# A change to a kernel

A Trainium2 kernel in raw Bass. Each change is traced through the code before it is run; then its result is given, and at the end why.

## The inputs

From the reference program:

~~~python
D_MODEL = 1024
BATCH = 1
SEQ = 1024
DEPTH = 1
GRID_W = 64
CTX_LEN = 256
H_A = 8
KV_A = 2
G_A = H_A // KV_A
DH_A = 64
WINDOW = 128
BLOCK = 128
BAND = BLOCK + 2 * WINDOW
H_B = 8
NOPE_B = 64
ROPE_B = 32
V_B = 64
Q_RANK = 384
KV_RANK = 256
MLA_SCALE = (NOPE_B + ROPE_B) ** -0.5
W_QA = H_A * DH_A
W_KA = KV_A * DH_A
W_VA = KV_A * DH_A
IN_WIDTHS = (W_QA, W_KA, W_VA, Q_RANK, KV_RANK, ROPE_B)
IN_DIM = sum(IN_WIDTHS)
SPLIT_POINTS = tuple(int(v) for v in np.cumsum(IN_WIDTHS)[:-1])
MIX_DIM = H_A * DH_A + H_B * V_B
N_EXPERTS = 16
CAP_FACTOR = 2
D_FF = 512
ROPE_BASE = 10000.0
EPS = 1e-6
CHUNK = 64
GDN_HEADS = 4
GDN_DK = 128
GDN_DV = 128
GDN_CONV = 4
ATT_HEADS = 8
ATT_DH = 64
ATT_BAND = 9
REL_CLIP = 128
D_FF_2 = 2816
FFN_CONV = 3
KEY_A = GDN_HEADS * GDN_DK
VAL_A = GDN_HEADS * GDN_DV
WIDTH_B = ATT_HEADS * ATT_DH
IN_SIZES = (KEY_A, KEY_A, VAL_A, VAL_A, GDN_HEADS, GDN_HEADS,
            WIDTH_B, WIDTH_B, WIDTH_B, D_MODEL, D_MODEL)
D_IN = sum(IN_SIZES)
def setup_inputs(seed=0):
    out = dict(first_inputs(seed))
    for name, value in second_inputs(seed + 1).items():
        if name != "x":
            out[name + "_2"] = value
    return out
def setup_inputs(seed=0):
    import zlib
    import numpy as np
    out = dict(_drawn_inputs(seed))
    spreads = {}
    factors = {'ctx': 2.696,
     'b_mod': 6.66,
     'norm_attn': 8.0,
     'norm_ffn': 6.896,
     'sink': 8.0,
     'q_norm': 8.0,
     'kv_norm': 8.0,
     'w_q_up': 2.856,
     'norm_mix_w_2': 4.714,
     'gdn_norm_w_2': 7.558,
     'norm_ffn_w_2': 13.36,
     'conv_ffn_b_2': 14.256,
     'norm_final_w_2': 7.48,
     'rel_bias_2': 3.419}
    for name, (base, spread) in spreads.items():
        noise = np.random.default_rng([zlib.crc32(name.encode()), seed]).standard_normal(out[name].shape)
        drawn = base * np.exp(spread * noise) if base else spread * noise
        out[name] = __import__('jax').numpy.asarray(drawn.astype(out[name].dtype))
    for name, factor in factors.items():
        out[name] = (out[name] * factor).astype(out[name].dtype)
    return out
~~~

## The kernel

This version passes the check below. Parts that the changes do not touch are left out, as marked.

~~~python
import numpy as np
import concourse.bass as bass
from concourse import mybir
F32 = mybir.dt.float32
BF16 = mybir.dt.bfloat16
U32 = mybir.dt.uint32
I32 = mybir.dt.int32
ALU = mybir.AluOpType
ACT = mybir.ActivationFunctionType
AX = mybir.AxisListType
P = 128
D = 1024
KD = D // P
SEQ, CTX = 1024, 256
NT, NC = SEQ // P, CTX // P
NK = NT + NC
BANK = 512
# ... lines 18 to 24 left out
W_Q, W_K, W_V, W_CKV, W_KR, W_CQ = 0, 512, 640, 768, 1024, 1056
W_IN = 1440
# ... lines 27 to 45 left out
class Core:
    def __init__(self, nc):
        self.nc = nc
        self.ps = nc.alloc_psum_tensor("banks", [P, 8 * BANK], F32)
# ... lines 50 to 52 left out
    def sem(self, name):
        self.mine.append(self.nc.alloc_semaphore(name))
        return self.mine[-1]
    def kept_sem(self, name):
        return self.nc.alloc_semaphore(name)
# ... lines 58 to 65 left out
    def bank(self, b, n=BANK):
        return self.ps[:, BANK * b:BANK * b + n]
def transpose_groups(c, name, groups, ident):
    nc = c.nc
    tp, by_act, by_dve = (c.sem(f"{name}_{x}") for x in ("transposed", "out_act", "out_dve"))
    with nc.Block(no_gpsimd_drain=True) as block:
        @block.tensor
        def _(pe):
            for i, (pieces, target, _, _) in enumerate(groups):
                if i >= 8:
                    pe.wait_ge((by_act, by_dve)[i % 2], (i - 8) // 2 + 1)
                for j, piece in enumerate(pieces):
                    m = target.shape[0]
                    last = nc.tensor.transpose(c.ps[0:m, BANK * (i % 8) + P * j:BANK * (i % 8) + P * j + P],
# ... lines 80 to 82 left out
        def _(act):
            for i in range(0, len(groups), 2):
                pieces, target, scale, shift = groups[i]
                act.wait_ge(tp, i + 1)
                src = c.ps[0:target.shape[0], BANK * (i % 8):BANK * (i % 8) + P * len(pieces)]
                nc.scalar.activation(target, src, ACT.Identity, scale=1.0 if scale is None else scale,
                                     bias=0.0 if shift is None else shift).then_inc(by_act, 1)
        @block.vector
        def _(dve):
            for i in range(1, len(groups), 2):
                pieces, target, scale, shift = groups[i]
                dve.wait_ge(tp, i + 1)
                src = c.ps[0:target.shape[0], BANK * (i % 8):BANK * (i % 8) + P * len(pieces)]
                if shift is not None:
                    ins = nc.vector.tensor_scalar(target, src, scale, shift, ALU.mult, ALU.add)
                elif scale is not None:
# ... lines 99 to 191 left out
def project_in(c, k, d, x, junk, slab, part):
# ... lines 193 to 199 left out
    SET = 4 * BANK
# ... lines 201 to 213 left out
    with nc.Block(no_gpsimd_drain=True) as block:
        @block.sync
        def _(sp):
            for dst, src in k.late_constants:
                sp.dma_start(dst, src).then_inc(k.late_in, 16)
            for t in range(NT, NK):
                sp.dma_start(x[:, t - 4, :], d["ctx"][0, P * (t - NT):P * (t - NT) + P, :]).then_inc(k.tile_in[t], 16)
# ... lines 221 to 225 left out
        def _(pe):
# ... lines 227 to 255 left out
            for t in range(NK):
# ... lines 257 to 259 left out
                base = (t % 2) * SET
                h = k.hT[:, :, P * t:P * t + P] if t < NT else k.hcT[:, :, P * (t - NT):P * (t - NT) + P]
                cuts = [(0, 0, 512), (1, 512, 1024), (2, 1024, W_IN)] if t < NT else [(1, 512, 1024), (2, 1024, W_CQ)]
                for cut, (i, a, b) in enumerate(cuts):
# ... lines 264 to 268 left out
                    for q in range(KD):
                        last = nc.tensor.matmul(c.ps[:, base + a:base + b], h[:, q, :], k.w_in[i][:, q, 0:b - a],
                                                start=q == 0, stop=q == KD - 1)
                    if cut == len(cuts) - 1:
# ... lines 273 to 282 left out
        def _(dve):
# ... lines 284 to 324 left out
            for t in range(NK):
# ... lines 326 to 336 left out
                if t < NT:
                    rotate(k.qk_tok[:, t, 0:512], c.ps[:, (t % 2) * SET:(t % 2) * SET + 512], k.tmp[:, 0:512], k.rope_a[:, t], 8, 16).then_inc(vec, 1)
# ... lines 339 to 354 left out
        def _(act):
# ... lines 356 to 370 left out
            for t in range(NK):
# ... lines 372 to 375 left out
                base = (t % 2) * SET
# ... lines 377 to 381 left out
                nc.scalar.activation(raw[:, 0:512], c.ps[:, base + 512:base + 1024], ACT.Identity).then_inc(link, 1)
                width = 416 if t < NT else 32
                nc.scalar.activation(raw[:, 512:512 + width], c.ps[:, base + 1024:base + 1024 + width], ACT.Identity).then_inc(copied, 1)
# ... lines 385 to 401 left out
def project_up(c, k, d, which):
# ... lines 403 to 405 left out
    with nc.Block(no_gpsimd_drain=True) as block:
        @block.tensor
        def _(pe):
            pe.wait_ge(k.up_in[which], 16)
            for t in range(n):
# ... lines 411 to 415 left out
                for a in range(0, width, 512):
                    b = min(a + 512, width)
                    for q in range(nk):
                        last = nc.tensor.matmul(c.ps[:, base + a:base + b], lat[:, q, P * t:P * t + P], w[:, q, a:b],
# ... lines 420 to 422 left out
        def _(act):
            for t in range(n):
                act.wait_ge(mm, t + 1)
                base = (t % 4) * 2 * BANK
                if which == "q":
                    nc.scalar.activation(k.b_tok[:, t, :, :], c.ps[:, base:base + 768].rearrange("p (h e) -> p h e", h=HB),
                                         ACT.Identity).then_inc(act_done, 1)
                else:
                    nc.scalar.activation(k.v_b[:, t, :], c.ps[:, base + 512:base + 1024], ACT.Identity).then_inc(act_done, 1)
        @block.vector
        def _(dve):
            step = Chain(dve, link)
            for t in range(n):
# ... lines 436 to 446 left out
                    step.put(nc.vector.tensor_tensor(out, src, table[:, 0, :].unsqueeze(1).to_broadcast([P, HB, ROPE]), ALU.mult))
                    sin = table[:, 1, :].rearrange("p (a s f) -> p a s f", a=2, s=2)
                    for s in range(2):
                        step.put(nc.vector.tensor_tensor(o4[:, :, :, s, :], s4[:, :, :, 1 - s, :],
                                                         sin[:, :, s, :].unsqueeze(1).to_broadcast([P, HB, 2, 8]), ALU.mult))
                    step.wait()
                    nc.vector.tensor_tensor(src, out, k.tmp[:, 0:256].rearrange("p (h e) -> p h e", h=HB), ALU.add).then_inc(vec, 1)
                else:
                    nc.vector.tensor_copy(k.b_tok[:, t, :, 0:NOPE],
                                          c.ps[:, base:base + 512].rearrange("p (h e) -> p h e", h=HB)).then_inc(vec, 1)
        if which == "kv":
            @block.gpsimd
            def _(pool):
                src = k.kr_key[:, :, :].unsqueeze(2).to_broadcast([P, NK, HB, ROPE])
                for t in range(n):
                    nc.gpsimd.tensor_copy(k.b_tok[:, t, :, NOPE:QKB], src[:, t]).then_inc(kr, 1)
                pool.wait_ge(kr, n)
class Pair:
    def __init__(self, q, keys, values, out, masks=(), sink=None, bias=None):
        self.q, self.keys, self.values, self.out = q, keys, values, out
        self.masks, self.sink, self.bias = masks, sink, bias
        self.tiles = len(values[0])
def attend_pairs(c, k, name, pairs, bufs, bias_in=None, before=None):
    nc = c.nc
    scored, apart, negmax, exped, sunk, inverted, evened, turned, out_act, out_dve, mixed, taken, link = (
        c.sem(f"{name}_{s}") for s in ("scored", "apart", "negmax", "exped", "sunk", "inverted", "evened", "turned", "out_act", "out_dve",
                                       "mixed", "taken", "link"))
    prob, probT, col, pre = bufs
    n = len(pairs)
    TURN, SET = 6, 3
    pieces, of_pair, by = [], [], [0, 0]
    for s, pair in enumerate(pairs):
        mine = []
        for i, a in enumerate(range(0, 2 * pair.tiles, 4)):
            e = 0 if i < 2 else 1
            by[e] += 1
            mine.append(len(pieces))
            pieces.append((s, a, min(4, 2 * pair.tiles - a), e, by[e]))
        of_pair.append(mine)
    def second(u):
        return 2 * BANK if pairs[u].tiles <= 4 else 2 * BANK - P
    def scores(u, e, a, m):
        at = SET * BANK * (u % 2) + e * second(u) + a
        return c.ps[:, at:at + m]
# ... lines 491 to 510 stand in the diff
        return prob[:, s % 3, i // pair.tiles, P * (i % pair.tiles):P * (i % pair.tiles) + P]
    with nc.Block(no_gpsimd_drain=True) as block:
        if before is not None:
            block.sync(before)
        @block.tensor
        def _(pe):
            def turn(s, part):
# ... lines 518 to 525 stand in the diff
            n_apart = 0
            for s in range(-2, n + 1):
                u = s + 2
                if u < n:
                    pair = pairs[u]
                    if u >= 2:
                        pe.wait_ge(exped if pre is None else negmax, 2 * (u - 1) if pre is None else u - 1)
                    begun = set()
                    for e, a, key in pair.keys:
                        m = key.shape[-1]
                        bank = (e * second(u) + a) // BANK
                        if pair.tiles > 4 and e == 1 and a == 0:
                            pe.wait_ge(apart, n_apart)
                        last = nc.tensor.matmul(scores(u, e, a, m), pair.q[e], key, start=bank not in begun, stop=True,
                                                skip_group_check=True)
                        begun.add(bank)
                        if pair.tiles > 4 and e == 0 and a == BANK:
                            last.then_inc(apart, 1)
                            n_apart += 1
                    for e, a, mask in pair.masks:
                        last = nc.tensor.matmul(scores(u, e, a, P), k.ident_bf[:, :], mask, start=False, stop=True,
                                                skip_group_check=True)
                    last.then_inc(scored, 1)
                if 0 <= s < n:
                    turn(s, slice(0, 2))
                if s >= 1:
                    v = s - 1
                    out = product(v)
                    for e, done in ((0, out_act), (1, out_dve)):
# ... lines 555 to 562 stand in the diff
                            last = nc.tensor.matmul(out[64 * e:64 * e + 64, :], pairs[v].values[e][j],
                                             probT[:, v % 2, P * (e * tiles + j):P * (e * tiles + j) + P],
                                             start=j == 0, stop=j == tiles - 1, skip_group_check=True)
                    last.then_inc(mixed, 1)
                if 0 <= s < n:
                    turn(s, slice(2, 3))
        def piece_out(eng, s, e, copy, done):
            for g in of_pair[s]:
                _, a, m, by_engine, _ = pieces[g]
                if by_engine == e:
                    eng.wait_ge(turned, g + 1)
                    if s >= 2:
                        eng.wait_ge(mixed, s - 1)
                    copy(probT[:, s % 2, P * a:P * (a + m)], turn_bank(g, P * m)).then_inc(done, 1)
        @block.vector
        def _(dve):
            step = Chain(dve, link)
            def inverse(v):
                st = col[:, v % 4]
                dve.wait_ge(exped, 2 * (v + 1))
                if pairs[v].sink is not None:
                    dve.wait_ge(sunk, v + 1)
                    step(nc.vector.tensor_tensor(st[:, 2, :], st[:, 2, :], st[:, 4, :], ALU.add))
# ... lines 586 to 591 stand in the diff
                    if u >= 4:
                        dve.wait_ge(evened, 2 * (u - 3))
                    if pre is None:
                        step(nc.vector.reduce_max(st[:, 0, :], both(u), AX.X, negate=True))
                        step(nc.vector.scalar_tensor_tensor(st[:, 1, :], pair.sink, -1.0, st[:, 0, :], ALU.mult, ALU.min))
                        nc.vector.tensor_tensor(st[:, 3, :], pair.sink, st[:, 1, :], ALU.add).then_inc(negmax, 1)
                    else:
                        if u == 0:
                            dve.wait_ge(bias_in, 16)
                        if u >= 2:
                            dve.wait_ge(exped, 2 * (u - 1))
                        m = P * pair.tiles
                        for e in range(2):
                            step.put(nc.vector.tensor_tensor_reduce(out=pre[:, u % 2, e, 0:m], in0=scores(u, e, 0, m), in1=pair.bias[e],
                                                                    scale=1.0, scalar=NEG, op0=ALU.add, op1=ALU.max,
# ... lines 607 to 616 stand in the diff
                    nc.vector.tensor_copy(pairs[v].out, product(v)).then_inc(taken, 1)
                if 0 <= s < n:
                    piece_out(dve, s, 1, nc.vector.tensor_copy, out_dve)
        @block.gpsimd
        def _(pool):
            for s, pair in enumerate(pairs):
                m = P * pair.tiles
                pool.wait_ge(inverted, s + 1)
                for e in range(2):
                    nc.gpsimd.tensor_tensor(prob[:, s % 3, e, 0:m], prob[:, s % 3, e, 0:m], col[:, s % 4, 0, e:e + 1].to_broadcast([P, m]),
                                            ALU.mult).then_inc(evened, 1)
        @block.scalar
        def _(act):
            for s in range(-2, n):
                if s >= 0:
                    piece_out(act, s, 0, lambda o, i: nc.scalar.activation(o, i, ACT.Identity), out_act)
                u = s + 2
                if u < n:
                    pair, st = pairs[u], col[:, u % 4]
                    act.wait_ge(negmax, u + 1)
                    if pair.sink is not None:
                        nc.scalar.activation(st[:, 4, :], st[:, 3, :], ACT.Exp).then_inc(sunk, 1)
                    if u >= 3:
                        act.wait_ge(turned, of_pair[u - 3][-1] + 1)
                    m = P * pair.tiles
                    for e in range(2):
                        nc.scalar.activation(prob[:, u % 3, e, 0:m], scores(u, e, 0, m) if pre is None else pre[:, u % 2, e, 0:m],
                                             ACT.Exp, bias=st[:, 1, e:e + 1], accum_out=st[:, 2, e:e + 1]).then_inc(exped, 1)
def attend_latent(c, k, name, heads, bufs, d):
    nc = c.nc
    scored, negmax, exped, evened, turned, out_act, out_dve, mixed, taken, link = (
        c.sem(f"{name}_{s}") for s in ("scored", "negmax", "exped", "evened", "turned", "out_act", "out_dve", "mixed", "taken", "link"))
    prob, probT, col = bufs
    n, W, HALF = 2 * len(heads), NK * P, NK // 2
    TURN = 5
    def scores(u):
        return c.ps[:, W * (u % 2):W * (u % 2) + W]
    def cuts(u):
        at = W * (u % 2)
        edges = [at] + [b for b in range(0, 8 * BANK, BANK) if at < b < at + W] + [at + W]
        cuts = [(a - at, b - at) for a, b in zip(edges, edges[1:])]
        return (cuts[:2], cuts[2:]) if u % 2 == 0 else (cuts[1:], cuts[:1])
    def product(p):
        return c.bank(7, P)
    PART = ((0, 4), (4, 4), (8, 2))
    def turn_bank(u, i):
        at = BANK * (TURN + (3 * u + i) % 2)
        return c.ps[:, at:at + P * PART[i][1]]
    def turned_out(eng, u, i):
        if i == 1:
            eng.wait_ge(out_dve, u + 1)
        else:
            eng.wait_ge(out_act, 2 * u + (1 if i == 0 else 2))
# ... lines 670 to 672 left out
    with nc.Block(no_gpsimd_drain=True) as block:
# ... lines 674 to 688 left out
        def _(pe):
# ... lines 690 to 698 left out
            def mix(p, half):
                out = product(p)
                if half == 0:
# ... lines 702 to 704 left out
                    if p:
                        pe.wait_ge(taken, p)
# ... lines 707 to 713 left out
            def score(u, part):
                for a, b in cuts(u)[part]:
                    last = nc.tensor.matmul(scores(u)[:, a:b], heads[u // 2].q[u % 2], heads[u // 2].keys[u % 2][:, a:b],
                                            start=True, stop=True, skip_group_check=True)
                return last
            for s in range(-2, n + 2):
                u = s + 2
                if u < n:
                    if u >= 2:
                        pe.wait_ge(exped, u - 1)
# ... lines 724 to 727 left out
                if u < n:
                    if u:
                        pe.wait_ge(exped, u)
# ... lines 731 to 738 left out
        def _(dve):
            step = Chain(dve, link)
            for s in range(-2, n + 2):
                u = s + 2
                if 0 <= u - 1 < n:
                    st = col[:, (u - 1) // 2 % 4, :, (u - 1) % 2:(u - 1) % 2 + 1]
                    dve.wait_ge(exped, u)
                    step(nc.vector.reciprocal(st[:, 2, :], st[:, 1, :]))
                    nc.vector.tensor_scalar(prob[:, (u - 1) % 3, :], prob[:, (u - 1) % 3, :], st[:, 2, :], None, ALU.mult).then_inc(evened, 1)
                if u < n:
                    st = col[:, (u // 2) % 4]
                    dve.wait_ge(scored, u + 1)
                    nc.vector.reduce_max(st[:, 0, u % 2:u % 2 + 1], scores(u), AX.X, negate=True).then_inc(negmax, 1)
                if 0 <= s < n:
# ... lines 753 to 755 left out
                    nc.vector.tensor_copy(place(s, 1), turn_bank(s, 1)).then_inc(out_dve, 1)
                if s >= 3 and s % 2 == 1:
                    p = s // 2 - 1
                    dve.wait_ge(mixed, p + 1)
                    nc.vector.tensor_copy(heads[p].out, product(p)).then_inc(taken, 1)
        @block.scalar
        def _(act):
            for s in range(-2, n):
                if s >= 0:
# ... lines 765 to 767 left out
                    nc.scalar.activation(place(s, 0), turn_bank(s, 0), ACT.Identity).then_inc(out_act, 1)
                u = s + 2
                if u < n:
                    st = col[:, (u // 2) % 4]
                    act.wait_ge(negmax, u + 1)
                    if u >= 3:
                        act.wait_ge(turned, 3 * (u - 3) + 3)
                    nc.scalar.activation(prob[:, u % 3, :], scores(u), ACT.Exp, bias=st[:, 0, u % 2:u % 2 + 1],
                                         accum_out=st[:, 1, u % 2:u % 2 + 1]).then_inc(exped, 1)
                if s >= 0:
                    act.wait_ge(turned, 3 * s + 3)
                    nc.scalar.activation(place(s, 2), turn_bank(s, 2), ACT.Identity).then_inc(out_act, 1)
def first_attention(c, k, d, upto=99):
# ... lines 781 to 785 left out
    k.hcT = c.area("hcT", F + 18432, KD, CTX)
    k.w_in = [c.area(f"w_in{i}", F + 20480 + 4096 * i, KD, n) for i, n in enumerate((512, 512, W_IN - 1024))]
    k.junk = k.tmp
    k.w_in_in = [c.sem(f"w_in_in{i}") for i in range(3)]
    k.w_out_in = [c.kept_sem(f"w_out_in{i}") for i in range(2)]
    k.late_in = c.sem("late_constants_in")
    k.tile_in = [c.kept_sem(f"tile_in{t}") for t in range(NK)]
    k.up_in = {"q": c.sem("w_q_up_in"), "kv": c.sem("w_kv_up_in")}
    first_rows(c, k, d, x_all, later_x, c.area("wmod_ring", F + 32000, 3, KD, BANK), c.area("mod_parts", F + 44288, 4, BANK))
    k.qk_tok = c.area("qk_tok", F, NK, 640)
    k.lat_tok = c.area("lat_tok", F + 33024, NK, 640)
    k.kr_key = c.area("kr_key", F + 6400, NK, ROPE)
    k.v_a = c.area("v_a", F + 6720, NK, 128)
    k.raw = c.area("raw", F + 8000, 2, 928)
    k.lstat = c.area("lstat", F + 9856, 3, NK, 2)
    project_in(c, k, d, later_x, c.area("junk_in", F + 32000, D), c.area("wmod_slab", F + 42240, KD, BANK), c.area("mod_part", F + 46336, BANK))
    k.qT_a = c.area("qT_a", F + 10240, 4, SEQ)
    k.kT_a = c.area("kT_a", F + 14336, NK * P)
    k.cqT = c.area("cqT", F + 20480, KQ, SEQ)
    k.ckvT = c.area("ckvT", F + 23552, KKV, NK * P)
    k.w_q_up = c.area("w_q_up", F + 26112, KQ, 768)
    k.w_kv_up = c.area("w_kv_up", F + 28416, KKV, 1024)
    groups = []
    for t0 in (0, 4):
        for j in range(4):
            groups.append(([k.qk_tok[:, t, P * j:P * j + P] for t in g(t0)], k.qT_a[:, j, P * t0:P * t0 + BANK], DA ** -0.5, None))
        groups.append(([k.qk_tok[:, t, 512:640] for t in g(t0)], k.kT_a[:, CTX + P * t0:CTX + P * t0 + BANK], None, None))
        for q in range(KQ):
            groups.append(([k.lat_tok[:, t, 256 + P * q:256 + P * q + P] for t in g(t0)], k.cqT[:, q, P * t0:P * t0 + BANK],
                           k.q_norm[:, q:q + 1], None))
        for q in range(KKV):
            groups.append(([k.lat_tok[:, t, P * q:P * q + P] for t in g(t0)], k.ckvT[:, q, CTX + P * t0:CTX + P * t0 + BANK],
                           k.kv_norm[:, q:q + 1], None))
    groups.append(([k.qk_tok[:, t, 512:640] for t in (8, 9)], k.kT_a[:, 0:CTX], None, None))
    for q in range(KKV):
        groups.append(([k.lat_tok[:, t, P * q:P * q + P] for t in (8, 9)], k.ckvT[:, q, 0:CTX], k.kv_norm[:, q:q + 1], None))
    transpose_groups(c, "turn_in", groups, k.ident)
    k.OT = c.area("OT", F + 38832, KD, SEQ)
    bufs = (c.area("prob", F + 30464, 3, 2, 5 * P), c.area("probT", F + 34304, 2, 10 * P), c.area("softmax_columns", F + 36864, 4, 5, 2), None)
    def up_weights(sp):
        sp.dma_start(k.w_q_up[:, :, :], d["w_q_up"]).then_inc(k.up_in["q"], 16)
        sp.dma_start(k.w_kv_up[:, :, :], d["w_kv_up"]).then_inc(k.up_in["kv"], 16)
    pairs = []
    for j in range(4):
        for qt in range(NT):
            lo, hi = max(qt - 1, 0), min(qt + 1, NT - 1)
            band = [k.kT_a[64 * e:64 * e + 64, CTX + P * lo:CTX + P * (hi + 1)] for e in range(2)]
            ctx = [k.kT_a[64 * e:64 * e + 64, 0:CTX] for e in range(2)]
            m = P * (hi - lo + 1)
            if m == 3 * P:
                keys = [(0, 2 * BANK // 2, band[0][:, 2 * P:3 * P]), (1, CTX, band[1]), (0, 0, ctx[0]), (1, P, ctx[1][:, P:CTX]),
                        (0, CTX, band[0][:, 0:2 * P]), (1, 0, ctx[1][:, 0:P])]
            else:
                keys = [(0, 0, ctx[0]), (1, 0, ctx[1]), (0, CTX, band[0]), (1, CTX, band[1])]
            masks = []
            for e in range(2):
                if lo < qt:
                    masks.append((e, CTX, k.mask_prev[:, :]))
                if hi > qt:
                    masks.append((e, CTX + P * (hi - lo), k.mask_next[:, :]))
            tiles = [0, 1] + [NC + t for t in range(lo, hi + 1)]
            pairs.append(Pair([k.qT_a[64 * e:64 * e + 64, j, P * qt:P * qt + P] for e in range(2)], keys,
                              [[k.v_a[:, t, 64 * e:64 * e + 64] for t in tiles] for e in range(2)],
                              k.OT[:, j, P * qt:P * qt + P], masks,
                              k.sink[:, :].rearrange("p (e j) -> p j e", e=2)[:, j, :]))
    attend_pairs(c, k, "window", pairs, bufs, before=up_weights)
    k.b_tok = c.area("b_tok", F + 6720, NK, HB, QKB)
    qT_and_w = c.area("qT_b_and_w_out", F + 30464, HB, SEQ)
    k.qT_b = qT_and_w[0:QKB, :, :]
    project_up(c, k, d, "q")
    groups = [([k.b_tok[:, t, h, :] for t in g(t0)], k.qT_b[:, h, P * t0:P * t0 + BANK], QKB ** -0.5, None)
              for t0 in (0, 4) for h in range(HB)]
    transpose_groups(c, "turn_qb", groups, k.ident)
    k.v_b = c.area("v_b", F + 14400, NK, 512)
    project_up(c, k, d, "kv")
    k.kT_b = c.area("kT_b", F + 19520, HB, NK * P, parts=QKB)
    groups = [([k.b_tok[:, t, h, :] for t in ts], k.kT_b[:, h, P * ts[0]:P * ts[0] + P * len(ts)], None, None)
              for ts in ([0, 1, 2, 3], [4, 5, 6, 7], [8, 9]) for h in range(HB)]
    transpose_groups(c, "turn_kb", groups, k.ident)
    bufs = (c.area("prob_b", F + 5440, 3, NK * P), c.area("probT_b", F + 9280, 2, 2, NK * P), c.area("softmax_columns_b", F, 4, 3, 2))
    heads = [Pair([k.qT_b[:, 2 * i + e, P * qt:P * qt + P] for e in range(2)], [k.kT_b[:, 2 * i + e, :] for e in range(2)],
                  [[k.v_b[:, t, 64 * (2 * i + e):64 * (2 * i + e) + 64] for t in range(NK)] for e in range(2)],
                  k.OT[:, 4 + i, P * qt:P * qt + P]) for i in range(HB // 2) for qt in range(NT)]
    k.w_out = [c.area("w_out0", F + 1024, KD, BANK)[:, :, :],
               qT_and_w[:, 0:HB // 2, :].rearrange("p h n -> p (h n)").rearrange("p (q n) -> p q n", n=BANK)]
    k.w_out_gated = c.kept_sem("w_out_gated")
    attend_latent(c, k, "latent", heads, bufs, d)
def mix_and_route(c, k, d):
    nc = c.nc
    product, first_out, combined, w_summed, rows_summed, squared, rooted, inverted, normed, turned, h_by_act, h_by_dve, logits = (
        c.sem(f"mix_{s}") for s in ("product", "first_out", "combined", "w_summed", "rows_summed", "squared", "rooted", "inverted", "normed",
                                    "turned", "h_by_act", "h_by_dve", "logits"))
    shifted, exped, soft, lists, ranked, listed, link = (
        c.sem(f"route_{s}") for s in ("shifted", "exped", "soft", "lists", "ranked", "listed", "link"))
    xn_out, y_out, router_in = [c.sem(f"xn_out{i}") for i in range(4)], c.sem("x1_out"), c.sem("router_in")
    x1, xn, h2T, junk, stat = k.x1, k.xn, k.h2T, k.junk, k.stat
    aff, affT, vals, idxs, idxf, rev, cols, sel = k.route
    wg, wu, wd = k.expert_w
    chosen, rated, rows_out = c.sem("route_chosen"), c.sem("route_rated"), c.sem("route_rows_out")
# ... lines 885 to 907 left out
    with nc.Block(no_gpsimd_drain=True) as block:
# ... lines 909 to 958 left out
        def _(pe):
# ... lines 960 to 975 left out
            def turn(t):
# ... lines 977 to 980 left out
                for q in range(KD):
                    last = nc.tensor.transpose(c.ps[:, 4 * BANK + P * q:4 * BANK + P * q + P], xn[:, t % 4, P * q:P * q + P], k.ident[:, :])
# ... lines 983 to 1028 left out
            for j in range(4):
                last = nc.tensor.transpose(c.ps[0:32 + NE, 6 * BANK + P * j:6 * BANK + P * j + P], aff[:, j, :], k.ident[:, :])
# ... lines 1031 to 1045 left out
        def _(act):
            def turned_out(t):
# ... lines 1048 to 1050 left out
                for q in range(4):
                    last = nc.scalar.activation(h2T[:, t % 2, q, :], c.ps[:, 4 * BANK + P * q:4 * BANK + P * q + P], ACT.Identity,
                                                scale=k.scale_f[:, q:q + 1], bias=k.mod[:, 16 + q, 0:1])
                last.then_inc(h_by_act, 1)
            def exponents(b):
                act.wait_ge(shifted, b + 1)
                a = aff[:, :, 32 * b:32 * b + NE]
                nc.scalar.activation(a, a, ACT.Exp).then_inc(exped, 1)
# ... lines 1059 to 1096 left out
        def _(dve):
# ... lines 1098 to 1101 left out
            def turned_out(t):
# ... lines 1103 to 1105 left out
                for q in range(4, 8):
                    last = nc.vector.tensor_scalar(h2T[:, t % 2, q, :], c.ps[:, 4 * BANK + P * q:4 * BANK + P * q + P], k.scale_f[:, q:q + 1],
# ... lines 1108 to 1117 left out
            def soften(b, part):
# ... lines 1119 to 1127 left out
                else:
                    dve.wait_ge(exped, b + 1)
# ... lines 1130 to 1198 left out
def experts(c, k, d):
# ... lines 1200 to 1205 left out
    with nc.Block(no_gpsimd_drain=True) as block:
# ... lines 1207 to 1243 left out
        def _(pe):
            def turn_x(e):
# ... lines 1246 to 1249 left out
                for q in range(KD):
                    last = nc.tensor.transpose(c.ps[:, P * q:P * q + P], x[:, e % 4, P * q:P * q + P], k.ident[:, :])
# ... lines 1252 to 1262 left out
            def turn_h(e):
                pe.wait_ge(s["gated"], e + 1)
                for f in range(KF):
                    last = nc.tensor.transpose(c.ps[:, 4 * BANK + P * f:4 * BANK + P * f + P], h[:, P * f:P * f + P], k.ident[:, :])
# ... lines 1267 to 1287 left out
        def _(act):
            def turned(e):
# ... lines 1290 to 1292 left out
                for q in range(4, 8):
                    last = nc.scalar.activation(xT[:, e % 2, q, :], c.ps[:, P * q:P * q + P], ACT.Identity,
# ... lines 1295 to 1309 left out
        def _(dve):
            def turned(e):
# ... lines 1312 to 1314 left out
                for q in range(4):
                    last = nc.vector.tensor_scalar(xT[:, e % 2, q, :], c.ps[:, P * q:P * q + P], k.scale_f[:, q:q + 1],
# ... lines 1317 to 1337 left out
def join_blocks(c, k, d, loads, x, xw, junk, stat, hT, w_z, w_ba, ring, ring_in, ba_rows, z, w_v, T, T3):
# ... lines 1339 to 1347 left out
    with nc.Block(no_gpsimd_drain=True) as block:
# ... lines 1349 to 1369 left out
        def turned_at(t, q):
            return c.ps[:, (4 + 2 * (t % 2)) * BANK + P * q:(4 + 2 * (t % 2)) * BANK + P * q + P]
        @block.scalar
        def _(act):
# ... lines 1374 to 1404 left out
            for t in range(NT):
                act.wait_ge(product, t + 1)
                nc.scalar.activation(z[:, t], c.bank(t % 4).rearrange("p (h n) -> p h n", h=GH), ACT.Silu).then_inc(copied, 1)
                if t == 5:
                    act.wait_ge(ba_made, 1)
                    nc.scalar.activation(ba_rows[:, :, :], c.ps[:, 4 * BANK:6 * BANK].rearrange("p (b n) -> p b n", b=2), ACT.Identity).then_inc(ba_out, 1)
# ... lines 1411 to 1515 left out
    at = F + 23552
# ... lines 1517 to 1561 left out
        at = max(self.points.values(), default=0)
# ... lines 1563 to 1621 left out
        flat, at = qv[:, :, :, :, :].rearrange("p h t r n -> p (h t r n)"), 2 * P * (NT * h + t0) - CHUNK
# ... lines 1623 to 1636 left out
        at = (2 * f + g) * K + K - 1 - j
# ... lines 1638 to 1768 left out
def delta_tokens(c, k, d, hT, w_v, v, qv, kT, v_tile, kd, kbg, vb, rows, fill):
    nc = c.nc
    rows_link = c.sem("first_rows_link")
    linear, exped, logged, gated, sums, exponents, scaled = (c.sem(f"gates_{s}") for s in ("linear", "exp", "log", "gate", "sums", "exponents",
# ... lines 1773 to 1781 left out
    with nc.Block(no_gpsimd_drain=True) as block:
# ... lines 1783 to 1824 left out
        def _(act):
# ... lines 1826 to 1830 left out
            nc.scalar.activation(G[:, G_LOG:G_LOG + 2, :], G[:, G_MIN:G_MIN + 2, :], ACT.Exp).then_inc(exped, 1)
            act.wait_ge(exped, 1)
# ... lines 1833 to 1890 left out
    spread, made, exps, exps_q, paired, at, placed, masked, one, base, t1, t1_out, z, sub, fin, uv_out, wt_out, link = (
        c.sem(f"inv_{s}") for s in ("spread", "made", "decay", "decay_q", "paired", "rows", "placed", "masked", "first", "base", "t1", "t1_out",
                                    "z", "sub", "final", "uv_out", "wt_out", "link"))
    gtri, gK, gQ, EK, EQ, LT, Lm, U, X, T = w
    LV, RING, C = 6, 4, CHUNK
    W = GH * C
    def bank(t, b, n=W):
        return c.bank(3 * (t % 2) + b, n)
# ... lines 1899 to 2059 left out
def delta_scan(c, k, qv, kd, PT, UV, S, Sg, Us, o, tq, z, fill, gates_turned):
# ... lines 2061 to 2064 left out
    with nc.Block(no_gpsimd_drain=True) as block:
# ... lines 2066 to 2073 left out
        def _(pe):
            for n in range(N):
# ... lines 2076 to 2088 left out
                for h in range(GH):
                    last = nc.tensor.matmul(c.ps[turned, 3 * BANK + P * h:3 * BANK + P * h + P], PT[rows, t, h, :],
# ... lines 2091 to 2106 left out
        def _(dve):
# ... lines 2108 to 2110 left out
            for n in range(N):
# ... lines 2112 to 2122 left out
                nc.vector.tensor_tensor(o[turned, t], hd(tq[turned, :]), hd(c.ps[turned, 3 * BANK:4 * BANK]), ALU.add).then_inc(ot, 1)
# ... lines 2124 to 2175 left out
def mix_branches(c, k, d, hT, aT, bT, big, small, S, T, Ta, Tb, part, pr, sig, w_o, x, slot, xn, norm_row, stat, junk, hT3, ffn_w, ffn_S, WT, copies):
# ... lines 2177 to 2243 left out
    with nc.Block(no_gpsimd_drain=True) as block:
# ... lines 2245 to 2320 left out
        def _(pe):
            def turn(n):
# ... lines 2323 to 2326 left out
                for q in range(KD):
                    last = nc.tensor.transpose(c.ps[:, 4 * BANK + P * q:4 * BANK + P * q + P], xn[:, n % 4, P * q:P * q + P], k.ident[:, :])
                last.then_inc(turned, 1)
            for g in range(N):
                arrived(pe, g)
                for m in ORDER:
# ... lines 2333 to 2344 left out
                    if first_of_kind(g) is not None and m in (6, 7, 4):
# ... lines 2346 to 2554 left out
def ffn_up(c, k, d, hT, raw, L1, L2, X2, act, acc, u, corners, T, part, chain, down):
# ... lines 2556 to 2610 left out
    with nc.Block(no_gpsimd_drain=True) as block:
# ... lines 2612 to 2646 left out
        def _(pool):
            def plain_sum(p, i, wait=None):
                for fi in range(2):
                    if wait is not None:
# ... lines 2651 to 2897 left out
def ffn_down(c, k, d, act_rows, last_rows, w, sums, x, stat, junk, out):
# ... lines 2899 to 2901 left out
    used, a_summed, b_summed, made, added, squared, meaned, rooted, inverted, scaled, stored = (
        c.sem(f"down_{s}") for s in ("used", "a_summed", "b_summed", "product", "added", "squared", "mean", "root", "inverse", "scaled",
# ... lines 2904 to 2916 left out
    for s in range(STEPS):
        left, _, right, _, _ = PRODUCTS[s // N]
        n_in[s % RING] += 16 * len(right)
        n_a, n_b = n_a + len(left) - 1, n_b + (len(right) - 1 if s >= SUMMED else 0)
        arrived.append(n_in[s % RING])
        a_count.append(n_a)
        b_count.append(n_b)
# ... lines 2924 to 3069 left out
def second_block(c, k, d, out):
    nc = c.nc
    at = [k.F2]
# ... lines 3073 to 3078 left out
    def loaded(name, *shape, dtype=F32):
        t = put(name, *shape, dtype=dtype)
        loads.append((t[:], d[name]))
# ... lines 3082 to 3110 left out
    join_blocks(c, k, d, loads, k.x2, c.area("x2_weighed", top - NT * D, NT, D),
                c.area("junk2", M + 16384, 2, D), c.area("join_stat", M + 18432, 7, NT), hT, k.w_z, w_ba, ring, ring_in,
                c.area("ba_rows", M + 22848, 2, BANK), c.area("z_rows", M + 4096, NT, GH, GDK), w_v, T, T3)
    qv, kT = c.area("q_and_v", M, GH, NT, 4, CHUNK), c.area("kT", M + 8192, GH, SEQ)
    v_tile = c.area("v_first", M + 39936, P)
    delta_features(c, k, d, hT, ring, ring_in, qv, kT, v_tile, c.area("feat_acc", M + 20480, 2, SEQ), c.area("feat_u", M + 22528, 2, SEQ),
                   c.area("feat_squares", M + 18432, 2, SEQ), T, T3,
                   [c.area(f"feat_w_sums{i}", M + 25088 + 1536 * i, 3, 4, P) for i in range(2)], c.area("feat_part", M + 24576, BANK),
                   c.area("square_rows", M + 28160, BANK), w_v)
    side = M + 36864
    qkT = c.area("band_qkT", M, 8, SEQ)
    fill = Filler(c, k, hT, c.area("side_ring", side, 2, KD, P), [c.area("side_stage", side + 2048, SEQ), k.tmp], qkT, d, 6)
    kd, vb, kbg = (c.area(n, M + 12288 + 4096 * i, NT, GH, GDK) for i, n in enumerate(("k_tok", "v_tok", "kb_tok")))
    H = GH * CHUNK
    gates_turned = c.sem("gates_turned")
    rows = (c.area("inv_gtri", M + 34816, H), c.area("inv_gK", M + 35072, 2, H), c.area("inv_gQ", M + 35584, 2, H))
    delta_tokens(c, k, d, hT, w_v, c.area("v_rows", M + 24576, NT, BANK), qv, kT, v_tile, kd, kbg, vb, rows, fill)
    PT = c.area("PT", M + 24576, NT, GH, CHUNK)
    B, W = M + 8192, M + 28672
    w = (*rows, c.area("inv_EK", side + 3584, 2, H),
         c.area("inv_EQ", side + 3072, 2, H), c.area("inv_LT", W, 2, H),
         c.area("inv_Lm", W + 4096, 2, 4, H), c.area("inv_U", W + 1024, 2, H), c.area("inv_X", W + 2048, 2, H), c.area("inv_T", W + 3072, 2, H))
    delta_inverse(c, k, qv, kT, kbg, vb, PT, w, fill, gates_turned)
    o, z = c.area("delta_out", W + 4096, NT, GH, P), c.area("z_again", W, NT, GH, GDK)
    delta_scan(c, k, qv, kd, PT, vb, c.area("state", B, BANK), c.area("state_decayed", B + 512, BANK),
               c.area("scan_u", B + 1024, BANK), o, c.area("scan_q", B + 1536, BANK), z, fill, gates_turned)
    k.oaT = c.area("oaT", c.words - 4096, 4, SEQ)
    v = c.area("band_v", M + 12288, NT, 512)
    bias = c.area("band_bias", M + 16384, HS, 5 * P)
    h_in = [c.sem("band_v_in"), c.kept_sem("bias_in")]
    gated_norm(c, k, o, z, c.area("gnorm_tmp", B + 2048, 2, BANK), k.cols, k.oaT,
               [(v[:, t, :], k.v_dram[t], h_in[0]) for t in range(NT)] + [(bias[:, :, :], d["bias"], h_in[1])], fill)
    with nc.Block(no_gpsimd_drain=True) as block:
        @block.tensor
        def _(pe):
            pe.wait_ge(fill.loaded, 16 * 6)
            pe.wait_ge(h_in[0], 16 * NT)
    c.recycle()
    obT = c.area("obT", c.words - 8192, 4, SEQ)
    bufs = (c.area("band_prob", M + 8192, 3, 2, 5 * P), c.area("band_probT", M + 21504, 2, 10 * P), c.area("band_cols", M + 24064, 4, 5, 2),
            c.area("band_pre", M + 24448, 2, 2, 5 * P))
    pairs = []
    for i in range(HS // 2):
        for qt in range(NT):
            lo = max(qt - 4, 0)
            n = qt - lo + 1
            key = [qkT[64 * e:64 * e + 64, 4 + i, P * lo:P * (qt + 1)] for e in range(2)]
            if n == 5:
                cuts = [(0, 512, 640), (1, 128, 384), (0, 0, 256), (1, 384, 640), (0, 256, 512), (1, 0, 128)]
            else:
                cuts = [(e, a, min(a + 256, P * n)) for a in range(0, P * n, 256) for e in range(2)]
            pairs.append(Pair([qkT[64 * e:64 * e + 64, i, P * qt:P * qt + P] for e in range(2)], [(e, a, key[e][:, a:b]) for e, a, b in cuts],
                              [[v[:, t, 64 * (2 * i + e):64 * (2 * i + e) + 64] for t in range(lo, qt + 1)] for e in range(2)],
                              obT[:, i, P * qt:P * qt + P],
                              bias=[bias[:, 2 * i + e, P * (5 - n):5 * P] for e in range(2)]))
    big = [c.area(f"gate_ring{i}", M + 27008 + 2048 * i, 2 * KD, P) for i in range(2)]
    k.branch_in = [c.sem(f"branch_in{i}") for i in range(2)]
    k.ffn_in = [c.sem(f"ffn_w_in{i}") for i in range(4)]
    def gate_weights(sp):
        for g in range(2):
            sp.dma_start(big[g][:, :, :], d["w_gates"][g]).then_inc(k.branch_in[g], 16)
    attend_pairs(c, k, "band", pairs, bufs, bias_in=h_in[1], before=gate_weights)
    small = [c.area("branch_ring0", M + 25600, KD, P), c.area("branch_ring1", M + 27008, KD, P)]
    hT3 = c.area("hT3", M + 8192, KD, SEQ)
    E = c.words
    raw = [[c.area(f"ffn_raw{i}", at, 2 * KD, P) for i, at in ((2 * n, a), (2 * n + 1, b))]
           for n, (a, b) in enumerate(((M + 16384, E - 6144), (E - 4096, E - 2048)))]
    x_2, k.ffn_summed = c.area("x_2", M + 18432, NT, D), c.sem("ffn_w_summed")
    first_sums = x_2[:, 0:3, :].rearrange("p i (f q n) -> p i f q n", f=2, n=P)
    mix_branches(c, k, d, hT, k.oaT, obT, big, small, c.area("gate_sums", M + 31104, 3, 4, P), c.area("gate_rows", M + 16384, 3, 4, BANK),
                 c.area("a_rows", M + 22528, 3, 2, BANK), c.area("b_rows", M + 19456, 3, 2, BANK), k.tmp[:, 0:BANK],
                 c.area("branch_out", M + 29056, 2, SEQ), c.area("sigmoids", M, 16, SEQ), [c.area(f"w_out_2_{i}", A + 4096 * i, KD, BANK) for i in range(2)],
                 x_2, (0, 4, 5, 6, 1, 2, 3, 7), c.area("xn_2", M + 26624, 4, D), c.area("norm_row_2", M + 30720, D),
                 k.stat, k.tmp, hT3, raw[0], first_sums,
                 [c.area(f"w_out_2_sums{i}", c.words - 4096 * (1 + i // 2) + 2048 * (i % 2), 4, BANK) for i in range(3)],
                 c.area("out_copies", M + 31744, 2, BANK))
    if LAST <= 4: return
    X, R = A + 6144, M + 18432
    L1 = [first_sums, c.area("ffn_w_sums1", R + 6144, 3, 2, 4, P)]
    L2 = [[c.area(f"ffn_split_sums{i}{g}", R + 6144 * i + 3072 + 1536 * g, 3, 2, 2, P) for g in range(2)] for i in range(2)]
    T, X2 = c.area("ffn_row_sums", A, 3, 4, BANK), c.area("ffn_split_rows", X, 4, 3, 2, BANK // 2)
    U = R + 12288
    acc, u = c.area("ffn_acc", X + 6144, 2, 2, SEQ), c.area("ffn_u", U, 2, 2, SEQ)
    assert X + 6144 + 4096 == M + 8192 and U + 4096 <= E - 6144
    flat_u = u[:, :, :, :].rearrange("p g f n -> p (g f n)")
    corners = [k.tmp[:, 256:768].rearrange("p (s n) -> p s n", s=2)]
    corners += [flat_u[:, at:at + 1536].rearrange("p (s n) -> p s n", s=2)[:, :, 0:256] for at in (BANK + 256, 2 * SEQ + 256)]
    chain = c.area("ffn_chain", k.F2, 2, 2, 256)
    rows_at = [R + 6144 + SEQ * f for f in range(6)] + [E - 4096 + SEQ * f for f in range(4)]
    rows_at += [M + 8192 + SEQ * f for f in range(8)] + [X + SEQ * f for f in range(4)]
    act_rows = [c.area(f"act_rows{f}", at, SEQ) for f, at in enumerate(rows_at)]
    k.act_dram = nc.dram_tensor("act_rows", (NF2, P, SEQ), F32).ap()
    k.act_in = [c.sem(f"act_in{f}") for f in range(NF2)]
    k.down_in = [c.sem(f"down_w_in{i}") for i in range(8)]
    down = [c.area(f"down_ring{i}", at, 2, BANK) for i, at in enumerate([A + 2048, A + 3072, A, A + 1024, A + 4096, A + 5120, X + 4096, X + 5120])]
    ffn_up(c, k, d, hT3, raw, L1, L2, X2, act_rows, acc, u, corners, T, k.tmp[:, :].rearrange("p (f n) -> p f n", f=2), chain, down)
    k.turn_down = 5
# ... lines 3208 to 3248 left out
def constants(c, k, d):
    at = [0]
# ... lines 3251 to 3257 left out
    def loaded(name, *shape, dtype=F32, late=False):
        t = put(name, *shape, dtype=dtype)
        (k.late_constants if late else k.constants).append((t[:], d[name]))
# ... lines 3261 to 3275 left out
    k.constants.append((k.pick[:, :], d["pick"]))
    k.late_constants.append((k.pick_all[:, :], d["pick_all"]))
# ... lines 3278 to 3315 left out
def layout(i):
    a = {n: np.asarray(v) for n, v in i.items()}
    x = {}
    x["x"], x["ctx"] = a["x"], a["ctx"]
# ... lines 3320 to 3363 left out
~~~

## The check

Each version is built for the chip and then run in the instruction-level simulator with its race detector on. The run must end, and the outputs must be finite and agree with the reference within bounds. A version can fail by a data race, a semaphore race, a deadlock, NaN or inf, wrong values, a read of memory that it has not written, or a refusal by the build. The simulator fills memory that was never written with NaN and refuses most reads of bytes that still belong to an earlier tile.

## Change 1, to the kernel above

~~~diff
--- before.py
+++ after.py
@@ -491,20 +491,12 @@
     def both(u):
         at = SET * BANK * (u % 2)
         return c.ps[:, at:at + 2 * second(u)].rearrange("p (e m) -> p e m", e=2)[:, :, 0:P * pairs[u].tiles]
-    freed, use_of_piece, use_of_product = [], {}, {}
-    for s in range(n + 1):
-        for i in range(3):
-            if i == 2 and s:
-                use_of_product[s - 1] = len(freed)
-                freed.append((taken, s))
-            if s < n and i < len(of_pair[s]):
-                g = of_pair[s][i]
-                use_of_piece[g] = len(freed)
-                freed.append(((out_act, out_dve)[pieces[g][3]], pieces[g][4]))
+    done_of = [((out_act, out_dve)[by_engine], count) for _, _, _, by_engine, count in pieces]
     def product(v):
-        return c.bank(TURN + use_of_product[v] % 2, P)
+        at = SET * BANK * (v % 2) + 5 * P
+        return c.ps[:, at:at + P]
     def turn_bank(g, m):
-        at = BANK * (TURN + use_of_piece[g] % 2)
+        at = BANK * (TURN + g % 2)
         return c.ps[:, at:at + m]
     def tile_of(s, i):
         pair = pairs[s]
@@ -518,8 +510,8 @@
                 for g in of_pair[s][part]:
                     _, a, m, _, _ = pieces[g]
                     pe.wait_ge(evened, 2 * s + 1 + (a + m - 1) // pairs[s].tiles)
-                    if use_of_piece[g] >= 2:
-                        pe.wait_ge(*freed[use_of_piece[g] - 2])
+                    if g >= 2:
+                        pe.wait_ge(*done_of[g - 2])
                     for j in range(m):
                         last = nc.tensor.transpose(turn_bank(g, P * m)[:, P * j:P * j + P], tile_of(s, a + j), k.ident[:, :])
                     last.then_inc(turned, 1)
@@ -555,8 +547,8 @@
                         mine = [pieces[g][4] for g in of_pair[v] if pieces[g][3] == e]
                         if mine:
                             pe.wait_ge(done, mine[-1])
-                    if use_of_product[v] >= 2:
-                        pe.wait_ge(*freed[use_of_product[v] - 2])
+                    if v >= 2:
+                        pe.wait_ge(taken, v - 1)
                     tiles = pairs[v].tiles
                     for j in range(tiles):
                         for e in range(2):
@@ -586,6 +578,8 @@
                 nc.vector.reciprocal(st[:, 0, :], st[:, 2, :]).then_inc(inverted, 1)
             for s in range(-2, n + 1):
                 u = s + 2
+                if 0 < u <= n:
+                    inverse(u - 1)
                 if u < n:
                     pair, st = pairs[u], col[:, u % 4]
                     dve.wait_ge(scored, u + 1)
@@ -607,10 +601,6 @@
                                                                     accum_out=st[:, 0, e:e + 1]))
                         step.wait()
                         nc.vector.tensor_scalar(st[:, 1, :], st[:, 0, :], -1.0, None, ALU.mult).then_inc(negmax, 1)
-                    if u:
-                        inverse(u - 1)
-                if u == n:
-                    inverse(n - 1)
                 if s >= 1:
                     v = s - 1
                     dve.wait_ge(mixed, v + 1)
~~~

### Trace

1. The hunks, in order.
   - Hunk 1 drops `freed`, `use_of_piece` and `use_of_product`, and adds `done_of`, indexed by piece. `product(v)` leaves banks 6/7 for column `SET * BANK * (v % 2) + 5 * P` inside the score sets. `turn_bank` now alternates by `g % 2`.
   - Hunk 2: the transposes of piece g wait on `done_of[g - 2]`.
   - Hunk 3: the product matmul waits `taken >= v - 1` when v >= 2.
   - Hunk 4: DVE runs `inverse(u - 1)` at the head of step s, for 0 < u <= n.
   - Hunk 5: the old `inverse` calls after the `negmax` work go.

2. Product geometry. For v even, columns 640..767; for v odd, 2176..2303. With 5 tiles, `second` is 896, so head 0 takes columns 0..639 of the set and head 1 takes 896..1535. The gap 640..895 holds the product, so no bytes overlap. With 4 tiles or fewer, the heads take 0..511 and 1024..1535, and the gap is free again. By bank the result differs: column 640 is in bank 1 of the set, and a 5-tile pair has scores in bank 1 at 512..639 and 896..1023. Does anything keep the engines apart on that bank? Step 6 follows this.

3. Turn banks. Piece g uses bank 6 + g % 2, so its previous user is g - 2. `done_of[g - 2]` selects `out_act` or `out_dve` with the count stored in `pieces`. In "window", pair 0 has 4 tiles, giving pieces 0 and 1, both ACT with counts 1 and 2. Pair 1 has 5 tiles, giving pieces 2 and 3 on ACT (counts 3 and 4) and piece 4 on DVE (count 1). Piece 4 waits for piece 2, `out_act` 3; a following piece 6 waits for `out_dve` 1. Each count is the increment of that evacuation, so reuse is guarded. Banks 6 and 7 no longer carry products, so no other user is missed.

4. Does the earlier `inverse` close a cycle? DVE step s first needs `exped` 2(s+2), that is, exp(s+1), which ACT issues in its step s-1. That needs `negmax` s+2, made by DVE step s-1, and ACT's pieces of pair s-1, turned in PE step s-1. Those transposes need `evened` of pair s-1, from `inverse(s-1)` in DVE step s-2, and at most the DVE piece of pair s-2, copied in DVE step s-2. Every dependency reaches an earlier DVE step. For the last trip s = n-2, u = n: `inverse(n-1)` waits `exped` 2n, which ACT reaches at u = n-1. At s = n-1, u = n+1 and the condition is false, so each pair is inverted once. No cycle.

5. Product reuse by products. Product 2 reuses product 0's columns; `pe.wait_ge(taken, v - 1)` gives `taken` >= 1, the copy of product 0. A middle trip, v = 10, waits 9, the copy of product 8. That closes product against product. It says nothing about the score readers of the same bank.

6. Now score readers against the product, in "window" (`pre` is None). Pairs within each j have tiles 4,5,5,5,5,5,5,4. PE at s = 0 issues scores(2), set 0, 5 tiles, banks 0, 1, 2. PE at s = 1 issues scores(3), turn(1, 0:2), then product(0) into column 640, bank 1. The readers of scores(2) are:
   - DVE step 0: `reduce_max(st[:, 0, :], both(u), ...)` with u = 2, spanning columns 512..639 and 896..1023 of bank 1.
   - ACT step 0, after `piece_out` of pair 0: `nc.scalar.activation(prob..., scores(u, e, 0, m) if pre is None ...)` with u = 2, e = 0 then e = 1. Both touch bank 1.

7. Which waits stand before product(0) on PE?
   - scores(3): `exped` >= 2*(3-1) = 4, the exps of pairs 0 and 1.
   - turn(1, 0:2): `evened` up to 2 + 1 + 7//5 = 4, pool work on pairs 0 and 1, following `inverse(0)` and `inverse(1)`; and `done_of[0]`, `done_of[1]`, which is `out_act` 2.
   - product(0): `out_act` 2; pair 0 has no DVE piece, so no `out_dve`; v = 0, so no `taken`.
   The exps of pair 2 make `exped` 5 and 6, and no wait above asks for more than 4. ACT issues its pair-0 copies before exp(2), so `out_act` 2 does not cover exp(2). On DVE, `inverse(1)` now precedes `reduce_max` of pair 2, so `evened` 4 does not cover that read either. PE may therefore write bank 1 while DVE or ACT reads bank 1 of scores(2).

8. A middle trip, v = 10 (5 tiles) with scores(12) (5 tiles): PE waits `out_dve` for pair 10, which DVE issues in step 10 after the `reduce_max` of pair 12, whose result is taken up before `negmax`. That may cover the maximum. exp(12) still follows ACT's pieces of pair 10 and is covered by nothing: scores(13) asks `exped` 24 = 2*12, the exps of pairs 0..11. The conflict with ACT recurs.

9. The reverse side: scores(v+4) against the copy of product(v). For v = 0, PE at s = 2 writes scores(4), set 0, with bank 1 in use, after `exped` >= 6. DVE copies product(0) at its step 1, after `mixed` 1. `exped` 6 needs only `negmax` 3 from DVE step 0, so it does not imply `taken` 1. PE may write bank 1 while DVE reads product(0). This is a second unordered pair.

10. Does a bank-level overlap count when the columns are disjoint? The Trainium skill's PSUM page says that two engines on one bank and quadrant at once raise a collision even at disjoint columns, and that readers mostly get wrong data. Scores, exps and the maximum span 128 partitions, so quadrants are shared with each product half. The kernel elsewhere separates by bank too: `attend_latent` cuts its scores at bank edges and waits `exped` before the shared one.

11. Could the product's `start=True` instead corrupt sums? It clears the written-bits of bank 1, but the masks of scores(2) were issued earlier on PE in step 0, and scores(4) opens bank 1 with its own start. The skill says matmuls complete in program order. No sum is left open, so values are not lost this way.

12. "band": exp reads `pre` in SBUF, so ACT leaves the score banks alone. The DVE reads remain, but "window" runs first.

13. Weighing: no cycle, no unwritten read, no byte overlap, and legal operands. The first fault is product(0) on PE against the exp (and maximum) of pair 2 in bank 1 during "window", unordered by any semaphore; the product copy against the next scores ranks second. The forecast is a PSUM bank conflict reported as a data race.

Verdict before the run: it fails with a data race (chance of passing: 8 in 100).

### Result

The version failed with a data race.

~~~text
PsumBankConflict: PSUM bank conflict (core 0): PE WRITE(banks) and the earlier DVE READ(banks) both use PSUM bank 1, partitions 0-31, and nothing orders them: the earlier instruction is DVE instruction #186 and engine PE is only synchronized with DVE instructions through #185.
Prior Instruction I-2648 : DVE TensorReduce wait:S[window_scored]>=3 out=[dt.float32@softmax_columns_1405_set+20:[[40, 128], [1, 2]]] in=[dt.float32@banks_set:[[4096, 128], [896, 2], [1, 640]]] op=AluOpType.max axis=AxisListType.X negate=True  update:S[window_link]++1
Current Instruction I-1477 :  PE Matmult wait:S[window_out_act]>=2 out=[dt.float32@banks_set+640:[[4096, 64], [1, 128]]] in=[dt.float32@probT_1404_set:[[2560, 128], [1, 128]], dt.float32@v_a_314_set:[[1280, 128], [1, 64]]] start_tensor_calc=True stop_tensor_calc=False tile_size=(128, 64) tile_position=(0, 0) 
~~~

## Trying a fix

Step 7 already found this: the PE matmul at `banks_set+640`, waiting `window_out_act` >= 2, is product(0), and DVE #186, waiting `window_scored` >= 3, is pair 2's `reduce_max` in bank 1. PE knows DVE only through #185. Step 9's reverse pair needs a wait too.

~~~diff
--- before.py
+++ after.py
@@ -523,4 +523,6 @@
                     if u >= 2:
                         pe.wait_ge(exped if pre is None else negmax, 2 * (u - 1) if pre is None else u - 1)
+                    if u >= 4:
+                        pe.wait_ge(taken, u - 3)
                     begun = set()
                     for e, a, key in pair.keys:
@@ -548,4 +550,5 @@
                         if mine:
                             pe.wait_ge(done, mine[-1])
+                    pe.wait_ge(exped, 2 * min(v + 3, n))
                     if v >= 2:
                         pe.wait_ge(taken, v - 1)
~~~

Waiting for pair v + 2's exps also covers its maximum, because each exp follows `negmax`. Waiting `taken` >= u - 3 orders scores(u) after the copy of product(u - 4). The new risk is a cycle: at PE step s the waits need ACT step s - 1 and DVE step s - 1, which need PE only through step s - 1. `min` caps the count at 2n. A left-out detail could still hide a fault, but success looks likely. Chance of passing: 90 in 100.

The patched version passed the check.

The run confirms that the two patched waits together clear the check, without a deadlock; neither hunk was run alone, and the patched version was not run on a chip. The patch cures the fault and adds more order than needed: `exped` is awaited even where pair v + 2 leaves the middle bank empty, and in "band", where the exps read `pre`. It keeps the whole change.

## Why change 1 failed

The deciding rule is the one in the Trainium skill's PSUM page: two engines on one bank and quadrant at the same time collide, disjoint columns included. Before the change the products took turns with the transposes in banks 6 and 7, behind the waits on `freed`, and shared no bank with scores. On a chip the page gives `PSUM_COLLISION` and mostly wrong data for colliding readers, so harm follows whenever the two accesses overlap in time.

The trace in hindsight. Steps 6, 7 and 10 decided it, and they hold. The failing run bears out the maximum's half of step 7. The exp half there and in step 8 was not shown, since the simulator stopped at the first conflict. Step 9's second pair follows from the printed waits, but no run shows it alone: the patched version orders it with `taken`. Step 8's "may cover" is left open by the runs.

To carry over. When a matmul output moves into a gap beside other live PSUM data, compare banks and quadrants as well as columns, and check that its waits reach the last read by another engine of each neighbour in that bank and quadrant, and that the neighbour's next writer waits for the output's copy.
